# A change to a kernel

A Trainium2 kernel in Tile for eight cores. Each change is traced through the code before it is run; then its result is given, and at the end why.

## The inputs

From the reference program:

~~~python
D_MODEL = 2048
BATCH = 1
SEQ = 256
DEPTH = 1
CHUNK = 64
N_MEM = 256
POOL_WINDOWS = (2, 4, 8, 16)
POOL_GROUPS = len(POOL_WINDOWS)
POOL_WIDTH = D_MODEL
POOL_GROUP_DIM = POOL_WIDTH // POOL_GROUPS
SSD_EXPAND = 2
SSD_INNER = SSD_EXPAND * D_MODEL
SSD_HEAD_DIM = 64
SSD_HEADS = SSD_INNER // SSD_HEAD_DIM
SSD_GROUPS = 8
SSD_STATE = 128
SSD_CONV = 4
SSD_CONV_DIM = SSD_INNER + 2 * SSD_GROUPS * SSD_STATE
N_BRANCH = 2
IN_COLS = POOL_WIDTH + SSD_INNER + SSD_CONV_DIM + SSD_HEADS + N_BRANCH * D_MODEL
X_HEADS = 4
X_HEAD_DIM = 128
X_WIDTH = X_HEADS * X_HEAD_DIM
D_FF = 5632
EPS = 1e-6
kernel_name = "hybrid_pool_ssd_macaron_sandwich_block"
~~~

The reference program's inputs, by name, type and shape, before any split over the cores:

~~~text
x: bfloat16 [1, 256, 2048]
mem: bfloat16 [1, 256, 2048]
ffn1_pre_g: bfloat16 [1, 2048]
ffn1_w1: bfloat16 [1, 2048, 5632]
ffn1_w3: bfloat16 [1, 2048, 5632]
ffn1_w2: bfloat16 [1, 5632, 2048]
ffn1_post_g: bfloat16 [1, 2048]
mix_pre_g: bfloat16 [1, 2048]
w_in: bfloat16 [1, 2048, 16448]
b_gate: bfloat16 [1, 4096]
pool_w: bfloat16 [1, 4, 512, 512]
pool_scale: bfloat16 [1, 2048]
w_pool_out: bfloat16 [1, 2048, 2048]
conv_w: bfloat16 [1, 4, 6144]
conv_b: bfloat16 [1, 6144]
dt_bias: bfloat16 [1, 64]
a_log: bfloat16 [1, 64]
d_skip: bfloat16 [1, 64]
ssd_norm_g: bfloat16 [1, 4096]
w_ssd_out: bfloat16 [1, 4096, 2048]
w_mix_out: bfloat16 [1, 2048, 2048]
mix_post_g: bfloat16 [1, 2048]
xattn_pre_g: bfloat16 [1, 2048]
mem_norm_g: bfloat16 [1, 2048]
w_q: bfloat16 [1, 2048, 512]
w_k: bfloat16 [1, 2048, 512]
w_v: bfloat16 [1, 2048, 512]
w_xo: bfloat16 [1, 512, 2048]
xattn_post_g: bfloat16 [1, 2048]
ffn2_pre_g: bfloat16 [1, 2048]
ffn2_w1: bfloat16 [1, 2048, 5632]
ffn2_w3: bfloat16 [1, 2048, 5632]
ffn2_w2: bfloat16 [1, 5632, 2048]
ffn2_post_g: bfloat16 [1, 2048]
~~~

## The kernel

This version passes the check below. Parts that the changes do not touch are left out, as marked.

~~~python
import numpy as np
import ml_dtypes
import concourse.bass as bass
from concourse import mybir
BF = mybir.dt.bfloat16
F32 = mybir.dt.float32
H = mybir.dt.float16
I32 = mybir.dt.int32
ALU = mybir.AluOpType
ACT = mybir.ActivationFunctionType
AX = mybir.AxisListType
GROUPS = [list(range(8))]
ALL = ("core_a", "core_b", "hbm")
EPS = 1e-6
D = 2048
KT = 16
BIG = 8
NWT = 7
RSLAT = 3.8
AGLAT = 4.0
AG2LAT = 4.5
def input_shard_spec():
# ... lines 23 to 42 left out
def _consts():
    i = np.arange(128)
    ident = np.eye(128)
    upper = (i[:, None] <= i[None, :]).astype(np.float32)
    strict = (i[:, None] > i[None, :]).astype(np.float32)
    ones = np.ones((128, 128))
    sel = (i[:, None] % 16 == np.arange(16)[None, :]).astype(np.float32)
    eps = np.zeros((128, 128))
    eps[0] = np.float16(EPS * D)
    eps[1] = np.float16(EPS * D - eps[0, 0])
    q = np.arange(136)[None, :]
    fan = (((q - 7) % 8 == 0) & ((q - 7) // 8 == i[:, None] % 16)).astype(np.float32)
    seg = (i[None, :] % 8 == i[:, None]).astype(np.float32)
    blk = (i[:, None] // 8 == i[None, :] // 8) / D
    c = np.concatenate([ident, upper, strict, ones, ones / D, ones / 512.0, sel, eps, fan, seg, blk], axis=1)
    return c.astype(np.float16)
def _pool_table():
    t = np.arange(256)
    out = np.zeros((8, 128, 3, 128), np.float32)
    for pid in range(8):
        w = (2, 4, 8, 16)[pid // 2]
        lo = np.maximum(t + 1 - w, 0)
        cnt = (t + 1 - lo).astype(np.float32)
        s = np.arange(256)
        m = ((s[:, None] <= t[None, :]) & (s[:, None] >= lo[None, :])) / cnt[None, :]
        m = m - np.eye(256)
        out[pid, :, 0] = m[0:128, 0:128]
        out[pid, :, 1] = m[0:128, 128:256]
        out[pid, :, 2] = m[128:256, 128:256]
    return out.reshape(8 * 128, 3 * 128).astype(np.float16)
def kernel(tc, ins, outs):
    with tc.sbuf_pool(name="sb", bufs=1) as sb, tc.psum_pool(name="pp", bufs=8) as pp:
        Kernel(tc, ins, outs, sb, pp).build()
class Order:
    def __init__(self):
        self.now, self.tasks, self.events, self.pending = 0.0, [], {}, []
    def add(self, rank, gen):
        self.tasks.append([rank, gen, self.now, None])
    def fire(self, name, delay):
        self.pending.append((name, delay))
    def run(self):
        while self.tasks:
            def usable(t):
                return max(t[2], self.events.get(t[3], 1e9) if t[3] else 0.0)
# ... lines 87 to 106 left out
class Kernel:
    def __init__(self, tc, ins, outs, sb, pp):
        self.tc, self.nc, self.sb, self.pp = tc, tc.nc, sb, pp
        self.ins, self.outs = ins, outs
        self.loads, self.depth = [], 5
        self.wgs, self.w2s = [], []
    def ps(self, shape, dtype=F32, name="ps"):
        n = int(np.prod(shape[1:]))
        full = 512 if dtype == F32 else 1024
        t = self.pp.tile([128, full], dtype, name=name, tag="ps")
        v = t[0:shape[0], 0:n]
        if len(shape) == 3:
            v = v.rearrange("p (a b) -> p a b", a=shape[1])
        return v
    def big(self, name, dtype=H):
        return self.sb.tile([128, 2048], dtype, name=name, tag="big4", bufs=BIG)
    def wt(self, name):
        return self.sb.tile([128, 8320], BF, name=name, tag="wt", bufs=NWT)
    def t2k(self, name, dtype=F32):
        n = 512 if dtype == F32 else 1024
        return self.sb.tile([128, n], dtype, name=name, tag="t2k", bufs=5)
    def t1k(self, name, dtype=H):
        n = 256 if dtype == F32 else 512
        return self.sb.tile([128, n], dtype, name=name, tag="t1k", bufs=6)
    def mm(self, out, lhsT, rhs, start, stop, after=None):
        r = self.nc.tensor.matmul(out, lhsT, rhs, start=start, stop=stop, skip_group_check=True)
        if after is not None:
            self.tc.add_manual_dep(
                r.ins, after.ins.name,
                mybir.DependencyInfo(mybir.DependencyClass.NoSync, mybir.DependencyReason.DATA),
                reason="bank start first")
        return r
    def bias_mm(self, out, row):
        self.mm(out, self.biasR[:], self.ident[0:64, row:row + 1].to_broadcast([64, 128]), start=True, stop=False)
    def load(self, out, in_, depth=3):
        d = self.nc.sync.dma_start(out, in_)
        if len(self.loads) >= (self.depth or depth):
            self.tc.add_manual_dep(
                d.ins, self.loads[-(self.depth or depth)].ins.name,
                mybir.DependencyInfo(mybir.DependencyClass.Sync, mybir.DependencyReason.DATA),
                reason="bounded load backlog")
        self.loads.append(d)
        return d
    @staticmethod
    def bc(ap, axis, n):
        u = ap.unsqueeze(axis)
        shape = list(u.shape)
        shape[axis] = n
        return u.to_broadcast(shape)
    def send(self, pairs, stream, repeat=None, rearrange=None, sizes=None):
        tc = self.tc
        with tc.collective(replica_groups=GROUPS, shared_outs=[o for o, _ in pairs], sems=1, stream=stream) as cc:
            (r,) = cc.sems
            n = 0
            for o, i in pairs:
                n += cc.remote_dma_broadcast_einops(o, i, remote_sem=r, repeat=repeat, rearrange=rearrange, sizes=sizes)
            cc.wait_inc(r, n, acquire=[o for o, _ in pairs])
    def setup(self):
        nc, sb, ins = self.nc, self.sb, self.ins
        pg = nc.gpsimd.partition_id()
        ctab = nc.inline_tensor(_consts(), name="ctab")
        ptab = nc.inline_tensor(_pool_table(), name="ptab")
        c = sb.tile([128, 1304], H, name="cpack")
        nc.scalar.dma_start(c[:], ctab[:, :])
        self.ident, self.U, self.Mst = (c[:, i * 128:(i + 1) * 128] for i in range(3))
        self.mask = self.U
        self.ones, self.onesD, self.ones512 = (c[:, (3 + i) * 128:(4 + i) * 128] for i in range(3))
        self.sel = c[:, 768:784]
        self.epsM, self.fan, self.seg, self.blkH = c[:, 784:912], c[:, 912:1048], c[:, 1048:1176], c[:, 1176:1304]
        self.identB = sb.tile([128, 128], BF, name="identB")
        nc.vector.tensor_copy(self.identB[:], self.ident)
        self.selB = sb.tile([128, 16], BF, name="selB")
        nc.vector.tensor_copy(self.selB[:], self.sel)
        self.onesDB = sb.tile([128, 128], BF, name="onesDB")
        nc.vector.tensor_copy(self.onesDB[:], self.onesD)
        self.ones512B = sb.tile([128, 128], BF, name="ones512B")
        nc.vector.tensor_copy(self.ones512B[:], self.ones512)
        self.gT = sb.tile([128, 8, 16], F32, name="gT")
        names = ["ffn1_pre_g", "ffn1_post_g", "mix_pre_g", "mix_post_g", "xattn_pre_g", "xattn_post_g", "ffn2_pre_g", "ffn2_post_g"]
        self.g = {nme: self.gT[:, v, :] for v, nme in enumerate(names)}
        row0 = sb.tile([16, 128], BF, name="row0", tag="t256", bufs=3)
        nc.scalar.dma_start(row0[:], ins[names[0]][0, :].rearrange("(k p) -> k p", p=128))
        p0 = self.ps([128, 16], BF, "gps0")
        nc.tensor.transpose(p0, row0[:], self.identB[0:16, 0:16])
        nc.vector.tensor_copy(self.gT[:, 0, :], p0)
        rows = sb.tile([128, 128], BF, name="rows", tag="t256", bufs=3)
        for v, nme in enumerate(names):
            if v:
                nc.gpsimd.dma_start(rows[(v - 1) * 16:v * 16, :], ins[nme][0, :].rearrange("(k p) -> k p", p=128))
        rows2 = sb.tile([128, 128], BF, name="rows2", tag="t256", bufs=3)
        nc.gpsimd.memset(rows2[:], 0.0)
        memg = sb.tile([128, 16], BF, name="memg")
        nc.gpsimd.dma_start(memg[:], ins["mem_norm_g"][0, :].rearrange("(p k) -> p k", p=128))
        self.memg = sb.tile([128, 16], F32, name="memgf")
        cw = ins["conv_w"][0]
        for j in range(4):
            nc.gpsimd.dma_start(rows2[16 + j * 4:20 + j * 4, :],
                                cw[j:j + 1, bass.ds(pg * 512, 512)].rearrange("j (i p) -> (j i) p", p=128))
        nc.gpsimd.dma_start(rows2[32:36, :], cw[:, bass.ds(4096 + pg * 128, 128)])
        nc.gpsimd.dma_start(rows2[36:40, :], cw[:, bass.ds(5120 + pg * 128, 128)])
        nc.gpsimd.dma_start(rows2[40:44, :], ins["ssd_norm_g"][0, :].rearrange("(k p) -> k p", p=128))
        nc.gpsimd.dma_start(rows2[44:48, :], ins["pool_scale"][0, :].rearrange("(k p) -> k p", p=128))
        bt = sb.tile([64, 128], BF, name="biasR")
        nc.gpsimd.memset(bt[:], 0.0)
        cb, bg = ins["conv_b"], ins["b_gate"]
        for r, src in ((0, cb[:, bass.ds(pg * 512, 512)]), (4, cb[:, bass.ds(4096 + pg * 128, 128)]),
                       (5, cb[:, bass.ds(5120 + pg * 128, 128)]), (32, bg[:, bass.ds(pg * 256, 256)]),
                       (34, bg[:, bass.ds(2048 + pg * 256, 256)])):
            v = src.rearrange("a (i p) -> (a i) p", p=128)
            nc.gpsimd.dma_start(bt[r:r + v.shape[0], :], v)
        hv = sb.tile([128, 3, 8], BF, name="hv")
        for i, nme in enumerate(("dt_bias", "a_log", "d_skip")):
            nc.gpsimd.dma_start(hv[:, i, :], ins[nme][0, :].partition_broadcast(128))
        self.Mp = sb.tile([128, 3, 128], H, name="Mp")
        nc.gpsimd.dma_start(self.Mp[:].rearrange("p a b -> p (a b)"), ptab[bass.ds(pg * 128, 128), :])
        xo = sb.tile([32, 2048], BF, name="xo", tag="big4", bufs=BIG)
        for h in range(2):
            nc.gpsimd.dma_start(xo[h * 16:(h + 1) * 16, :], ins["x"][0, bass.ds(h * 128 + pg * 16, 16), :])
        self.memgb = memg
        rg = sb.tile([8, 256], BF, name="rg")
        nc.gpsimd.dma_start(rg[:], ins["ffn2_post_g"][0, :].rearrange("(s j) -> s j", s=8))
        self.rg = rg
        self.pre = rows, rows2, bt, hv, xo
    def setup2(self):
        nc, sb = self.nc, self.sb
        rows, rows2, bt, hv, xo = self.pre
        p1 = self.ps([128, 112], BF, "gps")
        nc.tensor.transpose(p1, rows[0:112, :], self.identB[0:112, 0:112])
        nc.vector.tensor_copy(self.gT[:, 1:8, :].rearrange("p a b -> p (a b)"), p1)
        self.vT = sb.tile([128, 48], F32, name="vT")
        p2 = self.ps([128, 128], BF, "gps2")
        nc.tensor.transpose(p2, rows2[:], self.identB[:])
        nc.vector.tensor_copy(self.vT[:], p2[:, 0:48])
        nc.vector.tensor_copy(self.memg[:], self.memgb[:])
        self.ng = self.vT[:, 40:44]
        self.pscale = self.vT[:, 44:48]
        for nme in ("ffn1_post_g",):
            nc.vector.tensor_scalar(self.g[nme], self.g[nme], 0.5, None, ALU.mult)
        nc.vector.tensor_scalar(bt[0:32, :], bt[0:32, :], 0.5, None, ALU.mult)
        self.biasR = bt
        self.dtb = hv[:, 0, :]
        self.negA = sb.tile([128, 8], F32, name="negA")
        nc.scalar.activation(self.negA[:], hv[:, 1, :], ACT.Exp)
        nc.vector.tensor_scalar(self.negA[:], self.negA[:], -1.0, None, ALU.mult)
        self.hD = sb.tile([128, 8], F32, name="hD")
        nc.vector.tensor_scalar(self.hD[:], hv[:, 2, :], 1.0, None, ALU.mult)
        self.diagD = sb.tile([128, 4, 128], BF, name="diagD")
        for i in range(4):
            for o in (0, 1):
                q = slice(o * 64, o * 64 + 64)
                nc.vector.tensor_scalar(self.diagD[q, i, :], self.identB[q, :], self.hD[q, 2 * i + o:2 * i + o + 1], None, ALU.mult)
        self.blk = sb.tile([128, 128], F32, name="blk")
        nc.vector.tensor_copy(self.blk[:], self.blkH)
        p4 = self.ps([128, 256], name="gSps")
        self.mm(p4, self.seg[0:8, :], self.rg[:], start=True, stop=True)
        self.gS = sb.tile([128, 256], BF, name="gS")
        nc.scalar.activation(self.gS[:], p4, ACT.Copy, scale=0.5)
        self.diag = sb.tile([128, 24, 128], BF, name="diag")
        for j in range(4):
            for i in range(6):
                col = 16 + j * 4 + i if i < 4 else (32 + j if i == 4 else 36 + j)
                nc.vector.tensor_scalar(self.diag[:, j * 6 + i, :], self.identB[:], self.vT[:, col:col + 1], 0.5, ALU.mult, ALU.mult)
        p3 = self.ps([128, 16, 32], BF, "xops")
        for k in range(KT):
            nc.tensor.transpose(p3[:, k, :], xo[:, k * 128:(k + 1) * 128], self.identB[0:32, 0:32])
        self.hT = []
        for h in range(2):
            t = sb.tile([128, 16, 16], F32, name=f"hT{h}")
            nc.vector.tensor_copy(t[:], p3[:, :, h * 16:(h + 1) * 16])
            self.hT.append(t)
    def row_stats(self, src, name):
        xt = src
        sq = self.big(name + "sq", BF)
        ss = self.sb.tile([128, 2], F32, name=name + "ss", tag="ss2", bufs=3)
        self.nc.scalar.activation(sq[:], xt, ACT.Square, accum_out=ss[:, 0:1])
        return ss
    def row_scale(self, src, ss, name):
        self.rsqrt_sum(ss[:, 1:2], ss[:, 0:1])
        xn = self.big(name + "n")
        self.nc.vector.tensor_scalar(xn[:], src, ss[:, 1:2], None, ALU.mult)
        return xn
    def row_flip(self, xn, dst, gain, name, cs=range(4), strided=False):
        nc = self.nc
        for c in cs:
            p = self.ps([128, 4, 128], H, name + "T")
            for k in range(4):
                kk = c * 4 + k
                nc.tensor.transpose(p[:, k, :], xn[:].rearrange("t (p k) -> t k p", k=16)[:, kk, :] if strided
                                    else xn[:, kk * 128:(kk + 1) * 128], self.ident)
            if c % 2 == 0:
                nc.vector.tensor_tensor(dst[:, c * 4:c * 4 + 4, :], p, self.bc(gain[:, c * 4:c * 4 + 4], 2, 128), ALU.mult)
            else:
                for k in range(4):
                    kk = c * 4 + k
                    nc.scalar.activation(dst[:, kk, :], p[:, k, :], ACT.Copy, scale=gain[:, kk:kk + 1])
    def load_w13(self, w1, w3, gs=(0, 1, 2)):
        if 0 in gs:
            self.wgs.append([])
        for g in gs:
            if g == 2:
                continue
            t = self.wt(f"wg{g}")[:, 0:8192].rearrange("p (k n) -> p k n", k=16)
            for k in range(0, 16, 4):
                for i, w in enumerate((w1, w3)):
                    self.load(t[:, k:k + 4, i * 256:(i + 1) * 256],
                              w[0, k * 128:(k + 4) * 128, g * 256:(g + 1) * 256].rearrange("(k p) n -> p k n", p=128))
            self.wgs[-1].append(t)
        if 2 not in gs:
            return
        t = self.wt("wg2")[:, 0:6144].rearrange("p (k n) -> p k n", k=16)
        for k in (slice(0, 4), slice(4, 8), slice(8, 12), slice(12, 16)):
            r1, r3 = (w[0].rearrange("(k p) n -> p k n", p=128)[:, k, :] for w in (w1, w3))
            self.load(t[:, k, 0:192], r1[:, :, 512:704])
            self.load(t[:, k, 192:384], r3[:, :, 512:704])
        self.wgs[-1].append(t)
    def load_w2(self, w2):
        ts = [self.wt(f"w2{i}")[:, 0:6144].rearrange("p (k n) -> p k n", k=3) for i in range(2)]
        for k in range(5):
            for c in (slice(0, 1024), slice(1024, 2048)):
                self.load(ts[k // 3][:, k % 3, c], w2[0, k * 128:(k + 1) * 128, c])
        self.load(ts[1][0:64, 2, :], w2[0, 640:704, :])
        self.w2s.append([ts[k // 3][:, k % 3, :] if k < 5 else ts[1][0:64, 2, :] for k in range(6)])
    def wcol(self, g, k, j, i=0):
        o = i * 256 + j * 128 if g < 2 else j * 128
        return self.wg[g][:, k, o:o + 128]
    def gate_pair(self, a, b, hid):
        nc = self.nc
        shape = list(a.shape)
        n = int(np.prod(shape[1:]))
        th = self.t1k("th", F32)[0:shape[0], 0:n]
        if len(shape) == 3:
            th = th.rearrange("p (a b) -> p a b", a=shape[1])
        nc.scalar.activation(th, a, ACT.Tanh, scale=0.5)
        nc.vector.scalar_tensor_tensor(th, th, 1.0, a, ALU.add, ALU.mult)
        nc.vector.scalar_tensor_tensor(hid, th, 0.5, b, ALU.mult, ALU.mult)
    def tail_pair(self, a, hid4, hid5):
        nc = self.nc
        n = a[0].shape[1]
        b = self.t1k("tb", F32)[:, 0:n]
        nc.scalar.activation(b[0:64, :], a[1][64:128, :], ACT.Copy)
        nc.scalar.activation(b[64:128, :], a[2][0:64, :], ACT.Copy)
        c = self.t1k("tc", F32)[0:64, 0:n]
        nc.scalar.activation(c, a[2][64:128, :], ACT.Copy)
        self.gate_pair(a[1][0:64, :], c, hid5)
        self.gate_pair(a[0], b, hid4)
    def up_both(self, xT, g):
        hid = self.hid1
        if g < 2:
            accs = [self.ps([128, 2, 256], name=f"acc{j}") for j in range(2)]
            first = [None, None]
            for k in range(KT):
                for j in range(2):
                    for i in range(2):
                        r = self.mm(accs[j][:, i, :], self.wcol(g, k, j, i), xT[:, k, :], start=(k == 0 and i == 0),
                                    stop=(k == KT - 1), after=first[j])
                        first[j] = first[j] or r
            for j in range(2):
                self.gate_pair(accs[j][:, 0, :], accs[j][:, 1, :], hid[:, g * 2 + j, :])
            return
        a = [self.ps([128, 256], name=f"acc{j}") for j in range(3)]
        for j in (1, 2, 0):
            for k in range(KT):
                self.mm(a[j], self.wcol(2, k, j), xT[:, k, :], start=(k == 0), stop=(k == KT - 1))
        self.tail_pair(a, hid[:, 4, :], hid[0:64, 5, :])
    def ffn_up(self, h, u):
        hid = self.hid2[:, :, h * 128:(h + 1) * 128]
        for g in range(3):
            acc = self.ps([128, 4, 128], name="acc")
            for o, j, i in ((0, 0, 0), (1, 0, 1), (2, 1, 0), (3, 1, 1)) if g < 2 else ((1, 1, 0), (2, 2, 0), (0, 0, 0)):
                for k in range(KT):
                    self.mm(acc[:, o, :], self.wcol(g, k, j, i), self.ush(u, k), start=(k == 0), stop=(k == KT - 1))
                    if k % 4 == 3:
                        yield 0.265, 0.0
            pr = acc.rearrange("p (a b) t -> p a b t", b=2)
            if g < 2:
                self.gate_pair(pr[:, :, 0, :], pr[:, :, 1, :], hid[:, g * 2:g * 2 + 2, :])
            else:
                self.tail_pair([acc[:, j, :] for j in range(3)], hid[:, 4, :], hid[0:64, 5, :])
    def down(self, h, lhs, ws, name, dtype=H, scale=1.0):
        f = self.big(name, dtype)
        n = len(ws)
        for cg in range(4):
            p = self.ps([128, 512], name=name + "ps")
            for k, w in enumerate(ws):
                q = w.shape[0]
                self.mm(p, lhs[0:q, k, :], w[:, cg * 512:(cg + 1) * 512], start=(k == 0), stop=(k == n - 1))
                if k % 2 and k < n - 1:
                    yield 0.54, 0.0
            if cg % 2 == 0:
                self.nc.vector.tensor_scalar(f[:, cg * 512:(cg + 1) * 512], p, scale, None, ALU.mult)
            else:
                self.nc.scalar.activation(f[:, cg * 512:(cg + 1) * 512], p, ACT.Copy, scale=scale)
            if cg < 3:
                yield 0.54, 0.0
        self.rv[h] = rv = self.big(f"rv{h}", dtype)
        self.send([(rv[:], f[:])], f"s{h}", rearrange="R (S t) f -> S (R t) f", sizes={"t": 16})
        self.order.fire(f"rs{h}", RSLAT)
        yield 0.54, 0.0
    @staticmethod
    def ush(u, k):
        return u[:].rearrange("p (r k t) -> p r k t", r=8, k=16)[:, :, k, :]
    def reduce_tokens(self, h, dtype=H):
        rv = self.rv[h]
        sel = self.sel if dtype == H else self.selB[:]
        p = self.ps([128, 16, 16], name="fT")
        for k in range(KT):
            self.mm(p[:, k, :], rv[:, k * 128:(k + 1) * 128], sel, start=True, stop=True)
        return p
    def add_eps(self, p):
        self.mm(p, self.epsM, self.onesD[:, 0:p.shape[-1]], start=False, stop=True)
    def meansq(self, sq):
        p = self.ps([128, 16], name="ssq")
        for k in range(KT):
            self.mm(p, self.onesDB[:], sq[:, k, :], start=(k == 0), stop=False)
        self.add_eps(p)
        return p
    def rsqrt(self, out, x):
        v = self.nc.vector
        n = int(np.prod(out.shape[1:]))
        q = self.sb.tile([128, 128], F32, name="nq", tag="nq", bufs=2)[0:out.shape[0], 0:n]
        t = self.sb.tile([128, 128], F32, name="nt", tag="nt", bufs=1)[0:out.shape[0], 0:n]
        v.tensor_scalar(out.bitcast(I32), x.bitcast(I32), -0.5, 1596263007.0, ALU.mult, ALU.add)
        v.tensor_tensor(q, out, out, ALU.mult)
        v.tensor_tensor(q, q, x, ALU.mult)
        v.tensor_scalar(t, q, 0.5828467011451721, -1.6297098398208618, ALU.mult, ALU.add)
        v.tensor_tensor(t, t, q, ALU.mult)
        v.scalar_tensor_tensor(out, t, 2.048787832260132, out, ALU.add, ALU.mult)
    def rsqrt_sum(self, out, ss):
        n = int(np.prod(out.shape[1:]))
        x = self.sb.tile([128, 4], F32, name="nx", tag="nx", bufs=2)[0:out.shape[0], 0:n]
        self.nc.vector.tensor_scalar(x, ss, 1.0 / D, EPS, ALU.mult, ALU.add)
        self.rsqrt(out, x)
    def rstd(self, p, eps, n=16):
        r = self.sb.tile([128, 16], F32, name="rstd", tag="rstd", bufs=4)
        self.rsqrt(r[:, 0:n], p)
        return r
    def bnd_tile(self, name, dtype=F32):
        return self.sb.tile([128, 16, 16], dtype, name=name, tag="bf" if dtype == F32 else "bb", bufs=3)
    def post_norm(self, p, h, gpost):
        nc = self.nc
        sq = self.bnd_tile("sq", BF)
        nc.scalar.activation(sq[:], p, ACT.Square)
        fg = self.bnd_tile("fg")
        nc.vector.tensor_tensor(fg[:], p, self.bc(gpost, 2, 16), ALU.mult)
        yield 0.42, 0.6
        r = self.rstd(self.meansq(sq), EPS)
        nc.vector.tensor_tensor(fg[:], fg[:], self.bc(r[:], 1, 16), ALU.mult)
        nc.vector.tensor_tensor(self.hT[h][:], self.hT[h][:], fg[:], ALU.add)
    def pre_norm(self, h, gpre, dtype=H):
        nc = self.nc
        sq = self.bnd_tile("sq2", BF)
        nc.scalar.activation(sq[:], self.hT[h][:], ACT.Square)
        hg = self.bnd_tile("hg")
        nc.vector.tensor_tensor(hg[:], self.hT[h][:], self.bc(gpre, 2, 16), ALU.mult)
        yield 0.42, 2.9
        r = self.rstd(self.meansq(sq), EPS)
        u = self.bnd_tile("u", dtype)
        nc.vector.tensor_tensor(u[:], hg[:], self.bc(r[:], 1, 16), ALU.mult)
        self.u[h] = u
    def gather_u(self, h, dtype=H):
        ua = self.big(f"ua{h}", dtype)
        self.send([(ua[:].rearrange("p (r k t) -> p r k t", r=8, k=16), self.u[h][:])], f"s{h}", repeat="R p k t -> S p R k t")
        self.us[h] = ua
        self.order.fire(f"u{h}", 2.2 + AGLAT)
    def chain1(self, h):
        yield f"rs{h}"
        p = self.reduce_tokens(h)
        yield from self.post_norm(p, h, self.g["ffn1_post_g"])
        yield from self.pre_norm(h, self.g["mix_pre_g"])
        self.gather_u(h)
        yield 0.42, 0.0
    def load_kv(self, part):
        ins = self.ins
        if part == 0:
            t = self.wt("kvw")
            self.memr = t[:, 4096:6144]
            self.load(self.memr, ins["mem"][0])
            self.wkv = [t[:, i * 2048:(i + 1) * 2048].rearrange("p (k n) -> p k n", k=16) for i in range(2)]
            return
        for i, nme in enumerate(("w_k", "w_v")):
            self.load(self.wkv[i], ins[nme][0].rearrange("(p k) n -> p k n", p=128))
    def memory_norm(self):
        self.mt = self.big("memT")
        ss = self.row_stats(self.memr, "mem")
        self.memn = self.row_scale(self.memr, ss, "mem")
    def memory_kv(self, part):
        nc, sb = self.nc, self.sb
        mv = self.mt[:].rearrange("p (k t) -> p k t", k=16)
        for c in () if part else range(2):
            self.row_flip(self.memn, mv, self.memg, "mem", (2 * c, 2 * c + 1), True)
            yield 0.55, 0.0
        if not part:
            return
        kv = sb.tile([128, 2, 128], H, name="kv")
        for i in range(2):
            wv = self.wkv[i]
            p = self.ps([128, 128], name="kvps")
            for k in range(KT):
                if i == 0:
                    self.mm(p, wv[:, k, :], mv[:, k, :], start=(k == 0), stop=(k == KT - 1))
                else:
                    self.mm(p, mv[:, k, :], wv[:, k, :], start=(k == 0), stop=(k == KT - 1))
                if k % 4 == 3:
                    yield 0.265, 0.0
            nc.vector.tensor_copy(kv[:, i, :], p)
        yield "u1"
        self.kva = sb.tile([128, 8, 2, 128], H, name="kva")
        self.send([(self.kva[:], kv[:])], "kv", repeat="R p a m -> S p R a m")
        yield 0.0, 0.0
    def load_win(self):
        ps = self.nc.sync.partition_id()
        rows = self.ins["w_in"][0].rearrange("(k p) n -> p k n", p=128)
        def view(t, n):
            return t[:, 0:16 * n].rearrange("p (k n) -> p k n", k=16)
        def part(t, o, base, n, step):
            for k in range(0, 16, step):
                self.load(t[:, k:k + step, o:o + n], rows[:, k:k + step, bass.ds(base + ps * n, n)])
        self.wbc = view(self.wt("wbc"), 520)
        part(self.wbc, 0, 10240, 128, 4)
        part(self.wbc, 128, 11264, 128, 4)
        self.wxs = view(self.wt("wxs"), 512)
        part(self.wxs, 0, 6144, 512, 2)
        part(self.wbc, 256, 0, 256, 4)
        part(self.wbc, 512, 12288, 8, 16)
        self.wz = view(self.wt("wz"), 512)
        part(self.wz, 0, 2048, 512, 2)
        self.wga = view(self.wt("wga"), 512)
        part(self.wga, 0, 12352, 256, 4)
        part(self.wga, 256, 14400, 256, 4)
    def load_mix(self):
        sb, ins = self.sb, self.ins
        self.pw = sb.tile([128, 2, 512], BF, name="pw")
# ... lines 539 to 541 left out
        ws = m2[:, 0:8192].rearrange("p (k n) -> p k n", k=32)
# ... lines 543 to 548 left out
        self.wp, self.ws = wp, ws
        self.wmix = [m1[:, 4096 + k * 2048:4096 + (k + 1) * 2048] for k in range(2)]
        for k in range(2):
            for c in (slice(0, 1024), slice(1024, 2048)):
                self.load(self.wmix[k][:, c], ins["w_mix_out"][0, k * 128:(k + 1) * 128, c])
    def silu(self, acc, dst, n, half):
        nc = self.nc
        th = self.t2k("th2")[:, 0:n * 128].rearrange("p (a b) -> p a b", a=n)
        nc.scalar.activation(th, acc, ACT.Tanh, scale=half)
        nc.vector.scalar_tensor_tensor(dst, th, 1.0, acc, ALU.add, ALU.mult)
    def cols(self, name, h, n, w, o, bias=None):
        u = self.us[h]
        p = self.ps([128, n, 128], name=name)
        self.acc[name] = p
        for i in range(n):
            if bias is not None:
                self.bias_mm(p[:, i, :], bias + i)
            for k in range(KT):
                self.mm(p[:, i, :], w[:, k, o + i * 128:o + (i + 1) * 128], self.ush(u, k),
                        start=(bias is None and k == 0), stop=(k == KT - 1))
                if k % 4 == 3 and (k < KT - 1 or i < n - 1):
                    yield 0.265, 0.0
    def proj(self, h):
        nc, sb, st, order = self.nc, self.sb, self.st[h], self.order
        u = self.us[h]
        xb = sb.tile([128, 6, 131], H, name=f"xb{h}", tag="xb", bufs=2)
# ... lines 575 to 591 left out
        pN = sb.tile([128, 256], H, name=f"pN{h}", tag="pN", bufs=2)
        dt = sb.tile([128, 6, 8], F32, name=f"dt{h}", tag="dt", bufs=2)
# ... lines 594 to 596 left out
        nc.scalar.activation(z, z, ACT.Exp, scale=-1.0)
# ... lines 598 to 616 left out
        ab = sb.tile([128, 8], H, name="ab", tag="ab", bufs=2)
# ... lines 618 to 632 left out
    def proj_gates(self, h):
        yield from self.cols("gt", h, 4, self.wga, 0, bias=32)
        tg = self.t2k("tg")
        self.nc.scalar.activation(tg[:], self.acc["gt"].rearrange("p a b -> p (a b)"), ACT.Tanh, scale=0.5)
        self.st[h]["tg"] = tg
        self.order.fire(f"g{h}", 1.0)
        yield 0.265, 0.0
    def pool(self, h):
        nc, st = self.nc, self.st
# ... lines 642 to 650 left out
        pT = self.sb.tile([128, 2, 128], H, name="pT", tag="pT", bufs=1)
# ... lines 652 to 667 left out
    def ssd(self, h):
        nc, sb, st = self.nc, self.sb, self.st
        s = st[h]
        sT = sb.tile([128, 6, 128], H, name=f"sT{h}", tag="sT", bufs=2)
        s["sT"] = sT
        s["w"] = []
        def conv(i0, n):
            cv = self.ps([128, n, 128], name="cv")
            for i in range(n):
                c = i0 + i
                self.bias_mm(cv[:, i, :], c)
                for j in range(4):
                    self.mm(cv[:, i, :], self.diag[:, j * 6 + c, :], s["xb"][:, c, j:j + 128], start=False, stop=(j == 3))
                if i < n - 1:
                    yield 0.33, 0.0
            self.silu(cv, sT[:, i0:i0 + n, :], n, 1.0)
        def decay(srcs, cb, name):
            e = self.t2k(name, H)
            ev = e[:].rearrange("p (a b) -> p a b", a=8)
            for b in range(2):
                p = self.ps([128, 4, 128], name=name + "ps")
                for n, (l, rr) in enumerate(srcs(b)):
                    self.mm(p, l, rr, start=(n == 0), stop=(n == len(srcs(b)) - 1))
                nc.scalar.activation(ev[:, b * 4:(b + 1) * 4, :], p, ACT.Exp)
            nc.vector.tensor_tensor(ev, ev, self.bc(cb, 1, 8), ALU.mult)
            return ev
# ... lines 694 to 698 left out
        cbm = sb.tile([128, 128], H, name="cbm", tag="t256", bufs=3)
        nc.vector.tensor_tensor(cbm[:], p, self.mask, ALU.mult)
        if h == 1:
            p = self.ps([128, 128], name="cb2")
            self.mm(p, st[0]["sT"][:, 4, :], sT[:, 5, :], start=True, stop=True)
            cb2 = sb.tile([128, 128], H, name="cb2s", tag="t256", bufs=3)
# ... lines 705 to 722 left out
        X = sb.tile([128, 512], H, name=f"X{h}", tag="X", bufs=2)
# ... lines 724 to 727 left out
        first = None
# ... lines 729 to 731 left out
        for n, (src, wv) in enumerate(s["w"]):
            X = st[src]["X"]
# ... lines 734 to 741 left out
        sq = self.t1k("ysq", BF)
# ... lines 743 to 748 left out
        rs = sb.tile([128, 128], F32, name="yrs", tag="yrs", bufs=1)
# ... lines 750 to 761 left out
    def mix_out(self, h):
        nc, sb, st = self.nc, self.sb, self.st
# ... lines 764 to 783 left out
        m = sb.tile([128, 2, 128], H, name="m", tag="m", bufs=1)
# ... lines 785 to 799 left out
    def load_xattn(self):
        ins = self.ins
        self.wq = self.wt("wq")[:, 0:8192].rearrange("p (k n) -> p k n", k=16)
        v = ins["w_q"][0].rearrange("(k p) n -> p k n", p=128)
        for c in range(0, 16, 2):
            self.load(self.wq[:, c:c + 2, :], v[:, c:c + 2, :])
        t = self.wt("wxo")
        self.wxo = [t[:, hd * 2048:(hd + 1) * 2048] for hd in range(4)]
        for hd in range(4):
            for c in (slice(0, 1024), slice(1024, 2048)):
                self.load(self.wxo[hd][:, c], ins["w_xo"][0, hd * 128:(hd + 1) * 128, c])
    def chain2(self, h):
        nc, sb = self.nc, self.sb
# ... lines 813 to 823 left out
        qT = sb.tile([128, 4, 32], H, name="qT", tag="qT", bufs=1)
# ... lines 825 to 831 left out
        st = sb.tile([128, 4], F32, name="sst", tag="sst", bufs=2)
        scale = 1.0 / float(np.sqrt(128.0))
# ... lines 834 to 838 left out
        pr = sb.tile([128, 256], H, name="pr", tag="pr", bufs=1)
# ... lines 840 to 844 left out
        pT = sb.tile([128, 2, 128], H, name="prTs", tag="prT", bufs=1)
# ... lines 846 to 851 left out
        oT = sb.tile([128, 4, 16], H, name="oT", tag="oT", bufs=1)
# ... lines 853 to 859 left out
        yield from self.post_norm(ap, h, self.g["xattn_post_g"])
        yield from self.pre_norm(h, self.g["ffn2_pre_g"], BF)
        self.gather_u(h, BF)
        self.order.fire(f"v{h}", 2.2 + AGLAT)
        yield 0.42, 0.0
    def seg_rows(self, h):
        nc, sb = self.nc, self.sb
        yield f"v{h}"
        hz = self.big(f"hz{h}")
        nc.gpsimd.memset(hz[:], 0.0)
        hv = hz[:].rearrange("p (k t s) -> p k t s", k=16, s=8)
        for g in range(8):
            nc.vector.tensor_copy(hv[:, 2 * g:2 * g + 2, :, g], self.hT[h][:, 2 * g:2 * g + 2, :])
        yield 0.0, 5.0
        p = self.ps([128, 256], name="hS")
        for c in range(2):
            for g in range(8):
                k = 2 * g + c
                self.mm(p[:, c * 128:(c + 1) * 128], hz[:, k * 128:(k + 1) * 128], self.ident, start=(g == 0), stop=(g == 7))
            yield 0.53, 0.0
        hS = sb.tile([128, 256], H, name=f"hS{h}", tag="hS", bufs=2)
# ... lines 881 to 884 left out
    def chain3(self, h):
        nc, sb = self.nc, self.sb
# ... lines 887 to 893 left out
        ss = sb.tile([128, 2], F32, name="fss", tag="ss2", bufs=3)
        sq = self.t1k("fsq", BF)
        nc.scalar.activation(sq[:, 0:256], p, ACT.Square, accum_out=ss[:, 0:1])
        yield 1.06, 0.8 + 2.0 * (1 - h)
        q = self.ps([128, 1], name="fms")
        self.mm(q, self.blk[:], ss[:, 0:1], start=True, stop=False)
        self.add_eps(q)
        r = self.sb.tile([128, 16], F32, name="rstd", tag="rstd", bufs=4)
        self.rsqrt(r[:, 0:1], q)
        t = self.t1k("ft", F32)
        nc.vector.scalar_tensor_tensor(t[:], p, r[:, 0:1], self.gS[:], ALU.mult, ALU.mult)
        o = self.t1k("fo", BF)
        nc.vector.tensor_tensor(o[:, 0:256], t[:], self.hS[h][:], ALU.add)
        oa = self.big(f"oa{h}", BF)
        self.send([(oa[:].rearrange("p (r f) -> p r f", r=8), o[:, 0:256])], f"s{h}", repeat="R p f -> S p R f")
        nc.sync.dma_start(self.outs[0][0, h * 128:(h + 1) * 128, :].rearrange("(r t) (s j) -> (t s) r j", r=8, s=8),
                          oa[:].rearrange("p (r f) -> p r f", r=8))
        yield 0.1, 0.0
    def build(self):
        E = mybir.EngineType
        self.hS, self.st, self.us, self.u, self.rv, self.acc = [None] * 2, [{}, {}], [None] * 2, [None] * 2, [None] * 2, {}
        self.order = Order()
        with self.tc.manual_schedule(engines={E.PE, E.Activation, E.DVE}):
            self.order.add(9, self.main())
            for h in range(2):
                self.order.add(h, self.chain1(h))
                self.order.add(2 + 2 * h, self.ssd(h))
                self.order.add(3 + 2 * h, self.pool(h))
                self.order.add(6 + h, self.mixer_tail(h))
                self.order.add(h, self.chain2(h))
                self.order.add(h, self.chain3(h))
                self.order.add(8.5, self.seg_rows(h))
            self.order.run()
    def mixer_tail(self, h):
        yield from self.mix_out(h)
        self.order.fire(f"m{h}", 0.0)
        yield 0.0, 0.0
    def main(self):
        ins = self.ins
        xs = self.wt("xs")
        xTt = xs[:, 0:4096].bitcast(H).rearrange("p (k t) -> p k t", k=16)
        xr = [xs[:, 4096 + h * 2048:4096 + (h + 1) * 2048] for h in range(2)]
        for h in range(2):
            self.nc.sync.dma_start(xr[h], ins["x"][0, h * 128:(h + 1) * 128, :])
        warm = self.big("warm", BF)
        self.nc.vector.memset(warm[:, 0:512], 0.0)
        wp = self.ps([128, 512], name="warmps")
        for _ in range(14):
            self.mm(wp, warm[:, 0:128], warm[:, 0:512], start=True, stop=True)
        self.setup()
        g = self.g
        nc = self.nc
        ss = self.sb.tile([128, 6], F32, name="xss")
        sq = self.big("xsq", BF)
        nc.scalar.activation(sq[:], xr[0], ACT.Square, accum_out=ss[:, 0:1])
        sq2 = self.big("xsq2", BF)
        nc.vector.scalar_tensor_tensor(sq2[:, 0:1024], xr[1][:, 0:1024], 1.0, xr[1][:, 0:1024], ALU.mult, ALU.mult,
                                       accum_out=ss[:, 1:2])
        nc.scalar.activation(sq2[:, 1024:2048], xr[1][:, 1024:2048], ACT.Square, accum_out=ss[:, 2:3])
        nc.vector.tensor_tensor(ss[:, 1:2], ss[:, 1:2], ss[:, 2:3], ALU.add)
        self.rsqrt_sum(ss[:, 4:6], ss[:, 0:2])
        xn = []
        for h in range(2):
            xn.append(self.big(f"xn{h}"))
            nc.vector.tensor_scalar(xn[h][:], xr[h], ss[:, 4 + h:5 + h], None, ALU.mult)
        for c in range(4):
            for h in range(2):
                self.row_flip(xn[h], xTt[:, :, h * 128:(h + 1) * 128], g["ffn1_pre_g"], f"x{h}", (c,))
        self.load_w13(ins["ffn1_w1"], ins["ffn1_w3"])
        self.load_kv(0)
        self.load_w2(ins["ffn1_w2"])
        self.depth = None
        self.load_kv(1)
        self.load_win()
        self.load_mix()
        self.load_w13(ins["ffn2_w1"], ins["ffn2_w3"], (0,))
        self.load_xattn()
        self.hid1 = self.sb.tile([128, 6, 256], H, name="hid", tag="hid", bufs=1)
        self.wg = self.wgs[0]
        self.up_both(xTt, 0)
        self.up_both(xTt, 1)
        self.setup2()
        self.memory_norm()
        self.up_both(xTt, 2)
        yield 25.0, 1.0
        self.w2 = self.w2s[0]
        for h in range(2):
            yield from self.down(h, self.hid1[:, :, h * 128:(h + 1) * 128], self.w2, f"f{h}")
        yield from self.memory_kv(0)
        self.order.add(8, self.memory_kv(1))
        self.load_w13(ins["ffn2_w1"], ins["ffn2_w3"], (1, 2))
        self.load_w2(ins["ffn2_w2"])
        for h in range(2):
            yield f"u{h}"
            yield from self.proj(h)
            yield from self.proj_gates(h)
        self.wg, self.w2 = self.wgs[1], self.w2s[1]
        self.hid2 = self.sb.tile([128, 6, 256], BF, name="hid2", tag="hid", bufs=1)
        for h in range(2):
            yield f"v{h}"
            yield from self.ffn_up(h, self.us[h])
            yield 0.0, 1.0
            yield from self.down(h, self.hid2[:, :, h * 128:(h + 1) * 128], self.w2, f"f{h}", BF)
            self.order.fire(f"f{h}", 0.0)
            yield 0.0, 0.0
~~~

## The check

Each version is built for the chip and then run in the instruction-level simulator with its race detector on. The run must end, and the outputs must be finite and agree with the reference within bounds. A version can fail by a data race, a semaphore race, a deadlock, NaN or inf, wrong values, a read of memory that it has not written, or a refusal by the build. The simulator fills memory that was never written with NaN and refuses most reads of bytes that still belong to an earlier tile. Tile gives a tile its slot at its first write; tiles of one tag take their slots in the order in which the code first writes them, while other ready work may be reordered; a deadlock over slots is found when the kernel is built.

## Change 1, to the kernel above

~~~diff
--- before.py
+++ after.py
@@ -167,7 +167,7 @@
         ctab = nc.inline_tensor(_consts(), name="ctab")
         ptab = nc.inline_tensor(_pool_table(), name="ptab")
         c = sb.tile([128, 1304], H, name="cpack")
-        nc.scalar.dma_start(c[:], ctab[:, :])
+        nc.sync.dma_start(c[:], ctab[:, :])
         self.ident, self.U, self.Mst = (c[:, i * 128:(i + 1) * 128] for i in range(3))
         self.mask = self.U
         self.ones, self.onesD, self.ones512 = (c[:, (3 + i) * 128:(4 + i) * 128] for i in range(3))
@@ -240,6 +240,21 @@
         nc.vector.tensor_copy(self.memg[:], self.memgb[:])
         self.ng = self.vT[:, 40:44]
         self.pscale = self.vT[:, 44:48]
+        p4 = self.ps([128, 256], name="gSps")
+        self.mm(p4, self.seg[0:8, :], self.rg[:], start=True, stop=True)
+        self.gS = sb.tile([128, 256], BF, name="gS")
+        nc.scalar.activation(self.gS[:], p4, ACT.Copy, scale=0.5)
+        p3 = self.ps([128, 16, 32], BF, "xops")
+        for k in range(KT):
+            nc.tensor.transpose(p3[:, k, :], xo[:, k * 128:(k + 1) * 128], self.identB[0:32, 0:32])
+        self.hT = []
+        for h in range(2):
+            t = sb.tile([128, 16, 16], F32, name=f"hT{h}")
+            nc.vector.tensor_copy(t[:], p3[:, :, h * 16:(h + 1) * 16])
+            self.hT.append(t)
+    def setup3(self):
+        nc, sb = self.nc, self.sb
+        rows, rows2, bt, hv, xo = self.pre
         for nme in ("ffn1_post_g",):
             nc.vector.tensor_scalar(self.g[nme], self.g[nme], 0.5, None, ALU.mult)
         nc.vector.tensor_scalar(bt[0:32, :], bt[0:32, :], 0.5, None, ALU.mult)
@@ -257,23 +272,11 @@
                 nc.vector.tensor_scalar(self.diagD[q, i, :], self.identB[q, :], self.hD[q, 2 * i + o:2 * i + o + 1], None, ALU.mult)
         self.blk = sb.tile([128, 128], F32, name="blk")
         nc.vector.tensor_copy(self.blk[:], self.blkH)
-        p4 = self.ps([128, 256], name="gSps")
-        self.mm(p4, self.seg[0:8, :], self.rg[:], start=True, stop=True)
-        self.gS = sb.tile([128, 256], BF, name="gS")
-        nc.scalar.activation(self.gS[:], p4, ACT.Copy, scale=0.5)
         self.diag = sb.tile([128, 24, 128], BF, name="diag")
         for j in range(4):
             for i in range(6):
                 col = 16 + j * 4 + i if i < 4 else (32 + j if i == 4 else 36 + j)
                 nc.vector.tensor_scalar(self.diag[:, j * 6 + i, :], self.identB[:], self.vT[:, col:col + 1], 0.5, ALU.mult, ALU.mult)
-        p3 = self.ps([128, 16, 32], BF, "xops")
-        for k in range(KT):
-            nc.tensor.transpose(p3[:, k, :], xo[:, k * 128:(k + 1) * 128], self.identB[0:32, 0:32])
-        self.hT = []
-        for h in range(2):
-            t = sb.tile([128, 16, 16], F32, name=f"hT{h}")
-            nc.vector.tensor_copy(t[:], p3[:, :, h * 16:(h + 1) * 16])
-            self.hT.append(t)
     def row_stats(self, src, name):
         xt = src
         sq = self.big(name + "sq", BF)
@@ -299,6 +302,21 @@
                 for k in range(4):
                     kk = c * 4 + k
                     nc.scalar.activation(dst[:, kk, :], p[:, k, :], ACT.Copy, scale=gain[:, kk:kk + 1])
+    def load_w13_rows(self, w1, w3):
+        step = 1
+        self.wgs.append([])
+        for g in range(3):
+            t = self.wt(f"wg{g}")[:, 0:7744].rearrange("p (q n) -> p q n", n=704)
+            self.wgs[-1].append(t)
+            qs = range(11 * g, min(11 * g + 11, 32))
+            ks = [[q // 2 for q in qs if q % 2 == i] for i in range(2)]
+            runs = []
+            for i, w in enumerate((w1, w3)):
+                runs += [(ks[i][c:c + step], i, w) for c in range(0, len(ks[i]), step)]
+            for kk, i, w in sorted(runs, key=lambda r: (r[0][0], r[1])):
+                q = 2 * kk[0] + i - 11 * g
+                self.load(t[:, q:q + 2 * len(kk) - 1:2, :],
+                          w[0, kk[0] * 128:(kk[-1] + 1) * 128, :].rearrange("(k p) n -> p k n", p=128))
     def load_w13(self, w1, w3, gs=(0, 1, 2)):
         if 0 in gs:
             self.wgs.append([])
@@ -329,6 +347,9 @@
     def wcol(self, g, k, j, i=0):
         o = i * 256 + j * 128 if g < 2 else j * 128
         return self.wg[g][:, k, o:o + 128]
+    def wrow(self, k, i):
+        q = 2 * k + i
+        return self.wg[q // 11], q % 11
     def gate_pair(self, a, b, hid):
         nc = self.nc
         shape = list(a.shape)
@@ -349,25 +370,47 @@
         nc.scalar.activation(c, a[2][64:128, :], ACT.Copy)
         self.gate_pair(a[1][0:64, :], c, hid5)
         self.gate_pair(a[0], b, hid4)
-    def up_both(self, xT, g):
+    def up_both(self, xT, ks, accs, firsts, js=range(11), gate=False):
+        def one(k, j):
+            st, sp = k == 0, k == KT - 1
+            if j < 10:
+                t, q = self.wrow(k, j // 5)
+                r = self.mm(accs[j % 5][:, j // 5, :], t[:, q, j % 5 * 128:j % 5 * 128 + 128], xT[:, k, :],
+                            st and j < 5, sp, firsts[j % 5])
+                firsts[j % 5] = firsts[j % 5] or r
+                return
+            (t, q), (t3, q3) = self.wrow(k, 0), self.wrow(k, 1)
+            for h in range(2):
+                x = xT[:, k, h * 128:(h + 1) * 128]
+                if t is t3:
+                    o = accs[5][:, h, 0:128].rearrange("p (a b) -> p a b", a=2)
+                    r = self.mm(o, x, t[:, q:q + 2, 640:704], st and h == 0, sp, firsts[5])
+                    firsts[5] = firsts[5] or r
+                else:
+                    self.mm(accs[5][:, h, 0:64], x, t[:, q, 640:704], False, sp, firsts[5])
+                    self.mm(accs[5][:, h, 64:128], x, t3[:, q3, 640:704], False, sp, firsts[5])
+        if not gate:
+            for k in ks:
+                for b in range(5):
+                    one(k, b)
+                    one(k, b + 5)
+                one(k, 10)
+            return
         hid = self.hid1
-        if g < 2:
-            accs = [self.ps([128, 2, 256], name=f"acc{j}") for j in range(2)]
-            first = [None, None]
-            for k in range(KT):
-                for j in range(2):
-                    for i in range(2):
-                        r = self.mm(accs[j][:, i, :], self.wcol(g, k, j, i), xT[:, k, :], start=(k == 0 and i == 0),
-                                    stop=(k == KT - 1), after=first[j])
-                        first[j] = first[j] or r
-            for j in range(2):
-                self.gate_pair(accs[j][:, 0, :], accs[j][:, 1, :], hid[:, g * 2 + j, :])
-            return
-        a = [self.ps([128, 256], name=f"acc{j}") for j in range(3)]
-        for j in (1, 2, 0):
-            for k in range(KT):
-                self.mm(a[j], self.wcol(2, k, j), xT[:, k, :], start=(k == 0), stop=(k == KT - 1))
-        self.tail_pair(a, hid[:, 4, :], hid[0:64, 5, :])
+        for b in (5, 0, 1, 2, 3, 4):
+            for j in ((b, b + 5) if b < 5 else (10,)):
+                for k in ks:
+                    one(k, j)
+            if b < 5:
+                self.gate_pair(accs[b][:, 0, :], accs[b][:, 1, :], hid[:, b, :])
+                if b == 1:
+                    p = self.ps([64, 2, 128], H, "hid5T")
+                    for h in range(2):
+                        self.nc.tensor.transpose(p[:, h, :], h5[:, h * 64:(h + 1) * 64], self.ident)
+                    self.nc.vector.tensor_copy(hid[0:64, 5, :], p.rearrange("p a b -> p (a b)"))
+            else:
+                h5 = self.sb.tile([128, 128], H, name="h5", tag="t256", bufs=3)
+                self.gate_pair(accs[5][:, :, 0:64], accs[5][:, :, 64:128], h5[:].rearrange("p (a b) -> p a b", a=2))
     def ffn_up(self, h, u):
         hid = self.hid2[:, :, h * 128:(h + 1) * 128]
         for g in range(3):
@@ -387,10 +430,11 @@
         n = len(ws)
         for cg in range(4):
             p = self.ps([128, 512], name=name + "ps")
-            for k, w in enumerate(ws):
+            for m, k in enumerate((0, 1, 2, 3, 5, 4) if n == 6 else range(n)):
+                w = ws[k]
                 q = w.shape[0]
-                self.mm(p, lhs[0:q, k, :], w[:, cg * 512:(cg + 1) * 512], start=(k == 0), stop=(k == n - 1))
-                if k % 2 and k < n - 1:
+                self.mm(p, lhs[0:q, k, :], w[:, cg * 512:(cg + 1) * 512], start=(m == 0), stop=(m == n - 1))
+                if m % 2 and m < n - 1:
                     yield 0.54, 0.0
             if cg % 2 == 0:
                 self.nc.vector.tensor_scalar(f[:, cg * 512:(cg + 1) * 512], p, scale, None, ALU.mult)
@@ -933,35 +977,44 @@
         xs = self.wt("xs")
         xTt = xs[:, 0:4096].bitcast(H).rearrange("p (k t) -> p k t", k=16)
         xr = [xs[:, 4096 + h * 2048:4096 + (h + 1) * 2048] for h in range(2)]
-        for h in range(2):
-            self.nc.sync.dma_start(xr[h], ins["x"][0, h * 128:(h + 1) * 128, :])
+        self.nc.sync.dma_start(xr[0], ins["x"][0, 0:128, :])
+        self.nc.scalar.dma_start(xr[1], ins["x"][0, 128:256, :])
         warm = self.big("warm", BF)
         self.nc.vector.memset(warm[:, 0:512], 0.0)
         wp = self.ps([128, 512], name="warmps")
-        for _ in range(14):
+        for _ in range(24):
             self.mm(wp, warm[:, 0:128], warm[:, 0:512], start=True, stop=True)
         self.setup()
         g = self.g
         nc = self.nc
         ss = self.sb.tile([128, 6], F32, name="xss")
-        sq = self.big("xsq", BF)
-        nc.scalar.activation(sq[:], xr[0], ACT.Square, accum_out=ss[:, 0:1])
-        sq2 = self.big("xsq2", BF)
-        nc.vector.scalar_tensor_tensor(sq2[:, 0:1024], xr[1][:, 0:1024], 1.0, xr[1][:, 0:1024], ALU.mult, ALU.mult,
-                                       accum_out=ss[:, 1:2])
-        nc.scalar.activation(sq2[:, 1024:2048], xr[1][:, 1024:2048], ACT.Square, accum_out=ss[:, 2:3])
-        nc.vector.tensor_tensor(ss[:, 1:2], ss[:, 1:2], ss[:, 2:3], ALU.add)
+        sq = [self.big(f"xsq{h}", BF) for h in range(2)]
+        for h in range(2):
+            nc.scalar.activation(sq[h][:, 0:1024], xr[h][:, 0:1024], ACT.Square, accum_out=ss[:, h:h + 1])
+            nc.vector.scalar_tensor_tensor(sq[h][:, 1024:2048], xr[h][:, 1024:2048], 1.0, xr[h][:, 1024:2048], ALU.mult,
+                                           ALU.mult, accum_out=ss[:, 2 + h:3 + h])
+        nc.vector.tensor_tensor(ss[:, 0:2], ss[:, 0:2], ss[:, 2:4], ALU.add)
         self.rsqrt_sum(ss[:, 4:6], ss[:, 0:2])
-        xn = []
+        dg = []
         for h in range(2):
-            xn.append(self.big(f"xn{h}"))
-            nc.vector.tensor_scalar(xn[h][:], xr[h], ss[:, 4 + h:5 + h], None, ALU.mult)
+            dg.append(self.t1k(f"dg{h}")[:, 0:128])
+            nc.vector.tensor_scalar(dg[h], self.ident, ss[:, 4 + h:5 + h], None, ALU.mult)
+        gain = g["ffn1_pre_g"]
         for c in range(4):
             for h in range(2):
-                self.row_flip(xn[h], xTt[:, :, h * 128:(h + 1) * 128], g["ffn1_pre_g"], f"x{h}", (c,))
-        self.load_w13(ins["ffn1_w1"], ins["ffn1_w3"])
+                p = self.ps([128, 4, 128], name=f"x{h}T")
+                for k in range(4):
+                    self.mm(p[:, k, :], xr[h][:, (c * 4 + k) * 128:(c * 4 + k + 1) * 128], dg[h], start=True, stop=True)
+                dst = xTt[:, :, h * 128:(h + 1) * 128]
+                if h == 0:
+                    nc.vector.tensor_tensor(dst[:, c * 4:c * 4 + 4, :], p, self.bc(gain[:, c * 4:c * 4 + 4], 2, 128), ALU.mult)
+                else:
+                    for k in range(4):
+                        kk = c * 4 + k
+                        nc.scalar.activation(dst[:, kk, :], p[:, k, :], ACT.Copy, scale=gain[:, kk:kk + 1])
+        self.load_w13_rows(ins["ffn1_w1"], ins["ffn1_w3"])
+        self.load_w2(ins["ffn1_w2"])
         self.load_kv(0)
-        self.load_w2(ins["ffn1_w2"])
         self.depth = None
         self.load_kv(1)
         self.load_win()
@@ -970,16 +1023,20 @@
         self.load_xattn()
         self.hid1 = self.sb.tile([128, 6, 256], H, name="hid", tag="hid", bufs=1)
         self.wg = self.wgs[0]
-        self.up_both(xTt, 0)
-        self.up_both(xTt, 1)
+        accs = [self.ps([128, 2, 256], name=f"acc{b}") for b in range(6)]
+        firsts = [None] * 6
+        self.up_both(xTt, range(0, 11), accs, firsts)
         self.setup2()
-        self.memory_norm()
-        self.up_both(xTt, 2)
+        self.up_both(xTt, range(11, 12), accs, firsts)
+        self.up_both(xTt, range(12, 16), accs, firsts, gate=True)
         yield 25.0, 1.0
         self.w2 = self.w2s[0]
-        for h in range(2):
-            yield from self.down(h, self.hid1[:, :, h * 128:(h + 1) * 128], self.w2, f"f{h}")
+        hid = self.hid1
+        yield from self.down(0, hid[:, :, 0:128], self.w2, "f0")
+        self.setup3()
+        self.memory_norm()
         yield from self.memory_kv(0)
+        yield from self.down(1, hid[:, :, 128:256], self.w2, "f1")
         self.order.add(8, self.memory_kv(1))
         self.load_w13(ins["ffn2_w1"], ins["ffn2_w3"], (1, 2))
         self.load_w2(ins["ffn2_w2"])
~~~

### Trace

1. Hunks in order.
 - `setup`: the `cpack` load moves from the scalar to the sync queue.
 - `setup2`/`setup3`: the `gS` and `hT` blocks stay in `setup2`; `ffn1_post_g` halving, `biasR`, `negA`, `hD`, `diagD`, `blk`, `diag` go to `setup3`.
 - `load_w13_rows`: three `wt` tiles seen as [128, 11, 704], holding W1 and W3 rows interleaved by q = 2k+i.
 - `wrow`: maps (k, i) to a tile and a slot.
 - `up_both`: six PSUM tiles filled k by k, with a 64-wide tail computed token-major, plus `h5` (tag t256) and `hid5T` (tag ps).
 - `down`: contraction order 0,1,2,3,5,4.
 - `main` start: `xr[1]` on the scalar queue, 24 warm matmuls, statistics split by column halves, `dg` (tag t1k), normalisation by a matmul with a diagonal, `load_w2` ahead of `load_kv(0)`.
 - `main` middle: `setup2` between k ranges; `setup3`, `memory_norm` and `memory_kv(0)` between the two `down` calls.

2. Queue moves. `c` and `xr[0]` go on sync, `xr[1]` on scalar. The Trainium skill says that issuing engines share the same 16 DMA engines and that nothing orders two DMAs by queue. The readers (`identB` copy, Square on `xr[h]`) read tiles whose DMA write is tracked by Tile, so completion waits are made. No hand semaphore is involved. Closed.

3. `load_w13_rows` by hand. g=0: qs 0..10, ks = [0..5] for W1 and [0..4] for W3. For k=0, i=0: q=0, `t[:, 0:1:2, :]`, one row block [128,1,704]. For k=5, i=0: q=10. g=1: qs 11..21, W1 k 6..10, W3 k 5..10; k=5, i=1 gives q=11-11=0, and k=10, i=1 gives 10. g=2: qs 22..31, slots 0..9; k=15, i=1 gives 31-22=9. Width 11*704=7744 is below 8320. Slot 10 of the third tile is never written; the largest read is `wrow(15,1)` = (wg[2], 9). All reads land on written slots.

4. Do the lists line up? `self.wgs.append([])` and three appends make wgs[0]; the later `load_w13(..., (0,))` appends wgs[1], and `(1, 2)` extends `wgs[-1]`. `self.wg = self.wgs[0]` before `up_both`, wgs[1] before `ffn_up`, which still uses `wcol` on the old layout. Consistent.

5. `wt` slots, 7. First writes: xs, wg0, wg1, wg2, w20, w21, kvw = 7. The eighth, `wbc`, waits for a release; xs is free after the last `xT` read in `up_both`. Could the sync queue block on it ahead of something needed? Before `wbc` it has issued c, xr[0], all W1/W3, W2, `memr`, w_k and w_v. Everything that `up_both`, `down`, `memory_norm` and `memory_kv` need is already issued. `wxs`, `wz`, `wga` then take the wg slots, and the mix tiles can take w20/w21 after `down(1)`. `down(1)` now follows `memory_kv(0)`, which needs only `memn` and `memg`. No cycle.

6. Statistics. ACT writes `ss[:, h:h+1]` over columns 0:1024, DVE writes `ss[:, 2+h:3+h]` over 1024:2048, then columns 0:2 += 2:4. Both halves are covered once for each h, into F32. `rsqrt_sum(ss[:,4:6], ss[:,0:2])` uses `nx` [128,4] at n=2. Correct.

7. Normalisation by matmul. lhsT is `xr[h]` [128 tokens, 128 features], rhs is `dg[h]` = identity times rstd, so out = [feature, token] with each token scaled. Four outputs of 128 fp32 fill one bank, each `start=True, stop=True`. The Trainium skill says that first_mm clears bits over the bank and not data, and none of the four accumulates, so earlier quarters keep their values. For h=0 DVE reads the tile, for h=1 ACT; one reading engine per bank. `dst` lies in xs 0:4096 and `xr` in 4096:8192, so there is no overlap. `dg` in fp16 rounds rstd by at most about 5e-4. Bf16 stationary with fp16 moving is two legal 16-bit operands. Right.

8. `up_both`, k=0: b=0 runs j=0 with start True into `accs[0][:,0,:]`, then j=5 with start False into `accs[0][:,1,:]`, bits clear, so it overwrites; `firsts[0]` orders it. j=10, h=0: start True, out `accs[5][:,0,0:128]` as [128,2,64]; h=1: start False into columns 256:384 of the bank, bits clear, overwrites. k=5: q=10 and q=11 are in different tiles, so `t is t3` is false and two 64-column matmuls add to 0:64 and 64:128, the same places. k=10: q=20,21, both in wg[1] slots 9,10, rhs `t[:, 9:11, 640:704]`. k=15: slots 8,9, stop True. Ranges 0..10, 11, 12..15 cover 16 values once. Columns 128:256 and 384:512 of accs[5] are not read: the gate takes 0:64 and 64:128.

9. Is the gate's data well placed? `gate_pair(accs[5][:, :, 0:64], ...)` has n=128 and `th` in a 256-wide tile; each DVE instruction takes one PSUM tensor. `h5` [tokens, (h, feature)] is written at b=5, which comes first, and read at b=1. Transposing `h5[:, h*64:(h+1)*64]` gives [64,128] fp16, into an fp16 PSUM tile; the copy writes `hid[0:64,5,:]` with 256 tokens. Aligned pairs at unit step, so the skill's rule for 2-byte transposes is met. For b<5, `hid[:, b, :]` has W1 columns b*128 gated with W3 of the same columns; 640:704 matches `w2s` entry 5. Each gate reads a bank whose matmuls precede it, while PE writes another bank.

10. PSUM slots, 8. Six accs stay live across `setup2`, which uses p1, p2, p4, p3 through two remaining slots. p4 waits for the DVE copy of p1, p3 for the copy of p2; neither copy depends on later PE work. `warmps` and the normalisation tiles are finished before. `hid5T` comes when at least accs[5] is drained and two slots are spare. No stall that cannot clear.

11. Small pools. t256, 3 slots: row0, rows, rows2, then `h5`, which takes a slot after row0's transpose. t1k, 6 slots: two `dg` dead after step 7. big4, 8 slots: warm, xo, xsq0, xsq1, f0, rv0, memsq, memn fill it; memT takes a dead one, warm for example, and f1, rv1 likewise. xo is last read in `setup2`. SBUF allocations gain no new tag.

12. Moved setup work: who reads early? `chain1` reads `hT` (now `setup2`, earlier) and `g["ffn1_post_g"]`, halved only in `setup3` after `down(0)`. Could `chain1(0)` be written before the halving? It waits on `rs0`, fired with RSLAT 3.8; `down(0)` then yields 0.54, 0.0 and `main` is usable sooner than rs0 by `max(t[2], self.events.get(...))`. The lines of `run` are partly left out; on the printed `usable`, main resumes first and traces `setup3` before chain1. `biasR`, `negA`, `diagD`, `diag`, `blk` serve proj, ssd and chain3, after `u0`. `memg`, used by `memory_kv(0)`, stays in `setup2`.

13. `down`: order m=0..5 over k=0,1,2,3,5,4; start at m=0, stop at m=5; `lhs[0:64,5,:]` meets a 64-row `w`. The sum is unchanged, also for ffn2. `memr` is loaded well before `memory_norm` and the kvw tile is still held by later w_k/w_v reads.

14. Weighing. No fault found. The riskiest new access is the tail accumulation in accs[5], closed by `st and h == 0` with `firsts[5]`; next is the late halving of `ffn1_post_g`, closed by the 3.8 delay against 0.54. A pass is forecast.

Verdict before the run: it passes the check (chance of passing: 87 in 100).

### Result

The version passed the check.

## Why change 1 passed

A near version deadlocked:

~~~text
concourse.bass_interp.DeadlockException: Deadlock detected!
Tile dg1_211 (needed by I-212, InstTensorScalarPtr from kernel.py::1001) is waiting for a slot of tag 't256' of pool 'sb' (bufs=3); all of that tag's slots are held by dg0_209, rows2_160, rows_152.
Tile wbc_327 (needed by I-328, InstDMACopy from kernel.py::142) is waiting for a slot of tag 'wt' of pool 'sb' (bufs=7); all of that tag's slots are held by kvw_321, w20_308, w21_309, wg0_273, wg1_285, wg2_297, xs_104.
If the tiles on a line above must be live at the same time, raise bufs= for their tag or give some of them another tag.
[cut]
~~~

From that version to this one:

~~~diff
--- before.py
+++ after.py
@@ -998,6 +998,6 @@
         dg = []
         for h in range(2):
-            dg.append(self.sb.tile([128, 128], H, name=f"dg{h}", tag="t256", bufs=3))
-            nc.vector.tensor_scalar(dg[h][:], self.ident, ss[:, 4 + h:5 + h], None, ALU.mult)
+            dg.append(self.t1k(f"dg{h}")[:, 0:128])
+            nc.vector.tensor_scalar(dg[h], self.ident, ss[:, 4 + h:5 + h], None, ALU.mult)
         gain = g["ffn1_pre_g"]
         for c in range(4):
@@ -1005,5 +1005,5 @@
                 p = self.ps([128, 4, 128], name=f"x{h}T")
                 for k in range(4):
-                    self.mm(p[:, k, :], xr[h][:, (c * 4 + k) * 128:(c * 4 + k + 1) * 128], dg[h][:], start=True, stop=True)
+                    self.mm(p[:, k, :], xr[h][:, (c * 4 + k) * 128:(c * 4 + k + 1) * 128], dg[h], start=True, stop=True)
                 dst = xTt[:, :, h * 128:(h + 1) * 128]
                 if h == 0:
~~~

The version could most easily have broken over slots in the normalisation. `manual_schedule` takes PE, Activation and DVE in written order. There both `dg` tiles live at once, because the loop over `c` alternates `h`; `dg0` is not released until c=3, by which point `dg1` must already exist.

The near version put them in tag `t256` with 3 slots. Only `row0` had been released by its transpose, so `dg0` took that slot. The message lists `dg0_209`, `rows2_160` and `rows_152` as holders. `rows` and `rows2` are released by the transposes in `setup2`, written after `up_both(xTt, range(0, 11), ...)`, which needs `xTt`, which needs `dg1`. That is a cycle. The `wbc_327` line likely follows from it: `xs` holds `xr` and `xTt`, which the stalled work still reads.

`dg.append(self.t1k(f"dg{h}")[:, 0:128])` moves both to a tag of 6 slots with no earlier holder. `h5` remains in `t256`, but it is one tile, `row0`'s slot is free for it, and it is first written after `setup2`.

The rule, from the message and the code: a tile that waits for a slot of its tag needs at least one holder whose last use does not depend on it. Of the arithmetic, `st and h == 0` starts the accs[5] bank once, and the other columns overwrite on clear bits, as the PSUM page states.

On a chip. No chip run of this version is shown, and a pass in the simulator leaves that open.

The trace in hindsight. The forecast was right. Step 11 decided the slot question: the two `dg` tiles are in `t1k` with 6 slots, and `h5` alone joins `row0`, `rows` and `rows2` in `t256`. It left unsaid that `rows` and `rows2` are held until `setup2`, the fact on which the near version turned. Recounts of steps 3, 5, 8 and 10 agree with the code. One step errs, without harm to its conclusion: step 5 gives the wg slots to `wxs`, `wz` and `wga`, as if `wbc` waited for `xs`. But wg0 and wg1 (q 0 to 21, k up to 10) are last read in `up_both(xTt, range(0, 11), ...)`, while `xs` is read up to k=15, so `wbc` and `wxs` can take those two slots first. Step 12 rested on the partly left-out `run`, and its account of who reads `biasR`, `negA`, `diagD` and `diag` rested partly on left-out lines of proj and ssd. Step 5 guessed at the mix tiles, since load_mix is partly left out. The pass settles these doubts for the simulator.

To carry over. When a change puts new tiles in a shared tag under a manual schedule, list which holders of that tag are still unread, and, where they leave no slot free, check that an instruction releasing one of them does not come after work that needs the new tile.
